# A change to a kernel

A Trainium2 kernel in raw Bass. Each change is traced through the code before it is run; then its result is given, and at the end why.

## The inputs

From the reference program:

~~~python
D_MODEL = 1024
BATCH = 1
SEQ = 1024
DEPTH = 1
DEC_BATCH = 8
DEC_SEQ = 1
PAST_LEN = 1024
PAGE_SIZE = 128
HEAD_DIM = 64
A_HEADS = 8
A_KV_HEADS = 4
A_GROUP = A_HEADS // A_KV_HEADS
D_ATTN = A_HEADS * HEAD_DIM
IDX_HEADS = 8
IDX_DIM = 64
TOPK_MAX = 256
Q_BLOCK = 128
N_BUCKETS = 32
MAX_DISTANCE = 128
H_HEADS = 8
H_KEY = 64
H_VAL = 64
D_HKEY = H_HEADS * H_KEY
D_HGRN = H_HEADS * H_VAL
HG_CHUNK = 64
D_MIX = D_ATTN + D_HGRN
EPS = 1e-6
SPLIT_WIDTHS = (D_ATTN, A_KV_HEADS * HEAD_DIM, A_KV_HEADS * HEAD_DIM, D_ATTN,
                IDX_HEADS * IDX_DIM, IDX_HEADS, IDX_DIM,
                D_HKEY, D_HKEY, D_HGRN, D_HGRN)
D_IN = sum(SPLIT_WIDTHS)
kernel_name = 'hymba_dsa_hgrn2_step'
F32 = jnp.float32
_drawn_inputs = setup_inputs
def setup_inputs(seed: int = 0) -> dict:
    key = jax.random.key(seed)
    ks = jax.random.split(key, 16)
    n_pages = PAST_LEN // PAGE_SIZE
    n_pool = (DEC_BATCH * n_pages * 5) // 4
    nrm = jax.random.normal
    page_table = jax.random.permutation(ks[0], n_pool)[:DEC_BATCH * n_pages]
    page_table = page_table.reshape(DEC_BATCH, n_pages).astype(jnp.int32)
    return {
        'x_prompt': nrm(ks[1], (BATCH, SEQ, D_MODEL), F32),
        'x_sample': nrm(ks[2], (DEC_BATCH, DEC_SEQ, D_MODEL), F32),
        'cache_k': nrm(ks[3], (DEPTH, n_pool, PAGE_SIZE, A_KV_HEADS, HEAD_DIM), F32),
        'cache_v': nrm(ks[4], (DEPTH, n_pool, PAGE_SIZE, A_KV_HEADS, HEAD_DIM), F32),
        'cache_ik': nrm(ks[5], (DEPTH, n_pool, PAGE_SIZE, IDX_DIM), F32),
        'state_hgrn': 0.5 * nrm(ks[6], (DEPTH, DEC_BATCH, H_HEADS, H_KEY, H_VAL), F32),
        'page_table': page_table,
        'rel_bias': 0.5 * nrm(ks[7], (N_BUCKETS, A_HEADS), F32),
        'ln_g': 1.0 + 0.1 * nrm(ks[8], (DEPTH, D_MODEL), F32),
        'w_in': nrm(ks[9], (DEPTH, D_MODEL, D_IN), F32) * D_MODEL ** -0.5,
        'q_norm_g': 1.0 + 0.1 * nrm(ks[10], (DEPTH, HEAD_DIM), F32),
        'k_norm_g': 1.0 + 0.1 * nrm(ks[11], (DEPTH, HEAD_DIM), F32),
        'hgrn_lb': nrm(ks[12], (DEPTH + 1, D_HKEY), F32),
        'hgrn_norm_g': 1.0 + 0.1 * nrm(ks[13], (DEPTH, H_VAL), F32),
        'w_out': nrm(ks[14], (DEPTH, D_MIX, D_MODEL), F32) * D_MIX ** -0.5,
    }
def setup_inputs(seed=0):
    import zlib
    import numpy as np
    out = dict(_drawn_inputs(seed))
    spreads = {}
    factors = {'rel_bias': 3.125, 'q_norm_g': 8.0}
    for name, (base, spread) in spreads.items():
        noise = np.random.default_rng([zlib.crc32(name.encode()), seed]).standard_normal(out[name].shape)
        drawn = base * np.exp(spread * noise) if base else spread * noise
        out[name] = __import__('jax').numpy.asarray(drawn.astype(out[name].dtype))
    for name, factor in factors.items():
        out[name] = (out[name] * factor).astype(out[name].dtype)
    return out
~~~

## The kernel

This version passes the check below. Parts that the changes do not touch are left out, as marked.

~~~python
import numpy as np
import concourse.bass as bass
from concourse import mybir
from contextlib import ExitStack
F32 = mybir.dt.float32
F32R = mybir.dt.float32r
BF16 = mybir.dt.bfloat16
F16 = mybir.dt.float16
I32 = mybir.dt.int32
ACT = mybir.ActivationFunctionType
ALU = mybir.AluOpType
AX = mybir.AxisListType
# ... lines 13 to 15 left out
T = 1024
NT = T // P
SB = 8
TT = T + SB
PAST = 1024
NPG = PAST // P
NPOOL = 80
HD = 64
AH, KVH, IH, HH = 8, 4, 8, 8
NG = HH // 2
SUB = 32
NSUB = P // SUB
TOPK = 256
EPS = 1e-6
NEG = -1e30
# ... lines 31 to 35 left out
ROUNDS = 31
BR = SB * AH
def rows(i):
# ... lines 39 to 63 stand in the diff
IX_JOBS = 5
def jobs(u):
    kind = UNITS[u][0] if u < NU else "out"
    if u == 0:
        return [(x, "T", b, c) for x, b, c in FRONT]
    if u == 1 or u == NU - 1:
        return []
    if u == NU - 2:
# ... lines 72 to 80 left out
JOB0 = [0]
for _u in range(NU + NUO):
    JOB0.append(JOB0[-1] + len(jobs(_u)))
LOWS = JOB0[3]
# ... lines 85 to 87 left out
KEYS_ROWS_AT, SAMPLE_AT, SAMPLE_SUM_AT = 5, 21, 22
def lows_for(t, h):
    chunk = t // 3
# ... lines 91 to 102 stand in the diff
OPREV = [max([m for m in range(y) if OBANK[m] == OBANK[y]], default=-1) for y in range(len(OUTS))]
OEND = [max(y for y, o in enumerate(OUTS) if o[0] == v) + 1 for v in range(NUO)]
STAGED = ("v", "gh", "ga", "q", "k")
HGU = [UNITS.index(("hg", j)) for j in range(NG)]
STG_UNITS = [u for u in range(NU) if UNITS[u][0] in STAGED]
CHUNK0 = [JOB0[u + 2] + 4 for u in HGU]
EVENTS = {}
for _lag, _kind in ((2, "out"), (0, "intra"), (1, "keys")):
    for _j in range(NG):
        for _c in range(NT):
            EVENTS.setdefault(CHUNK0[_j] + _c + _lag, []).append((_kind, _j, _c))
SC0 = {t: sum(P * (x + 1) for x in range(2, t)) for t in range(2, NT)}
SCW = sum(P * (x + 1) for x in range(2, NT))
def hymba_step(nc, x_prompt, x_sample, w_main, w_ix, cache_kt, cache_v, cache_ikt, state, pages,
# ... lines 117 to 119 left out
    with ExitStack() as ctx:
# ... lines 121 to 149 left out
        STAT = sb("x_stats", [4, NT + 1])
# ... lines 151 to 162 left out
        CNT = sb("count", [7])
        NEED = sb("need", [7])
        U = sb("bits_so_far", [7], I32)
        XM = sb("sign_flip", [7], I32)
        CAND = sb("candidate", [7], I32)
        HIT = sb("bit_kept", [7], I32)
        SQK = sb("qk_square_sums", [3, NT + 1, 12])
        SHO = sb("ho_square_sums", [3, NT, 8])
        DE = sb("chunk_decay", [2, NT])
# ... lines 172 to 183 left out
        RS = sb("row_sum", [2, 8])
# ... lines 185 to 192 left out
        QS, KA, KB, _ = over(XR0, ("qT_stack", [AH, TT], F32R), ("kT_high", [KVH, TT], F32R),
# ... lines 194 to 196 left out
        QRS, KRS, _ = over(W0 - 4096, ("q_rows_sample", [512], F32), ("k_rows_sample", [KVH, 2, HD], F32))
# ... lines 198 to 203 left out
        OSM, _ = over(W0 + 16384, ("out_by_head", [SB, UW], F32))
        assert _e <= cur[0]
        S0 = cur[0]
        SC = sb("scores", [SCW])
        SCS = sb("scores_sample", [PAST + 32])
# ... lines 209 to 216 left out
        QR, KR, _ = over(S0 + SCW * 2, ("q_rows", [2, 512], F32), ("k_rows", [2, KVH, 2, HD], F32))
        SQ, _ = over(S0 + SCW * 2, ("square", [512], F32))
        XRS, YST, _ = over(S0 + SCW * 4, ("x_res", [2, UW], F32), ("y_rows", [2, UW], F32))
        MSKS, PTP, _e = over(S0 + SCW * 4, ("mask_sample", [PAST + 16], BF16), ("prob_T", [NPG, BR], F32))
        assert _e <= R0_, (_e, R0_)
        FB, QB, _ = over(R0_, ("decay_log", [T], F32), ("hq", [T], F32))
        PSM, _ = over(cur[0], ("prob_sample", [PAST + 4], F32))
        JK0 = cur[0]
        JK = sb("flag", [PAST + 8], F16)
        CU = sb("flag_count", [PAST + 8], F16)
        IKT2, _ = over(R0_, ("index_keys_T2", [PAST], F32))
        JA, _ = over(JK0, ("square_junk", [D], BF16))
        AGR, _ = over(JK0, ("agate_in", [2, 512], F32))
# ... lines 230 to 236 left out
        HV, HK, QI, ATB, HO, _e = over(I0, ("hv", [NT + 1, 512], F32), ("hk", [T], F32), ("q_decayed", [T], F32),
                               ("intra", [2, 2, P], F32), ("ho_rows", [NT, P], F32))
        QD, _ = over(_e - NT * P * 4, ("q_decayed_ref", [T], F32))
        assert _e <= cur[0], (_e, cur[0])
        AO, PB, _e = over(I0, ("attn_out", [NT + 1, 512], F32), ("prob", [3, T], F32))
        QPD, JKS, CUS, _ = over(I0, ("q_padded", [2, SB, BR], F32), ("flag_sample", [PAST + 8], F16),
                                ("flag_count_sample", [PAST + 8], F16))
        assert _e <= cur[0]
        TRF, ANT, _ = over(cur[0], ("causal_add_f", [P], F32), ("antidiagonal", [P], F32))
# ... lines 246 to 249 left out
        KT = sb("k_ref", [NT * SUB * 10])
# ... lines 251 to 260 left out
        IQP, _ = over(ST_OFF + 2048, ("iq_padded", [4, BR], F32))
# ... lines 262 to 292 left out
        OH, REL, _ = over(ST_OFF, ("bucket_of_distance", [UL], F32), ("rel_bias", [AH], F32))
        def row0(i):
            return min(i, NT) * P
# ... lines 296 to 301 stand in the diff
        for n in range(2 * SB):
# ... lines 303 to 311 stand in the diff
            SIDE.setdefault(VALUES_AT[b], []).append(("values", b))
        for m, v in HIGH_AT.items():
            SIDE.setdefault(m, []).append(("weights", v))
        for x, m in enumerate(MIX_AT):
            SIDE.setdefault(m - 2, []).append(("mix_rows", x))
            SIDE.setdefault(m, []).append(("mix", x))
        for y, m in enumerate(OUT_AT):
            SIDE.setdefault(m, []).append(("out", y))
            SIDE.setdefault(m + 1, []).append(("residual", y))
# ... lines 321 to 325 left out
        def inverse_root(eng, link, out, x, tmp, done=None):
# ... lines 327 to 336 left out
        def load_weights(sp, u):
            w = width(u)
            for h in range(2):
                n = 2 * u + h
                ge(sp, s["weights_low_ready"], n - 1)
                src = w_ix[h] if u == UIX else w_main[u if u < UIX else u - 1, h]
                sp.dma_start(WR[:, h, :, 0:w], src).then_inc(s[f"weights_in{h}"], 16)
        def split_w(gp, u):
            w = width(u)
            for h in range(2):
                gp.wait_ge(s["weights_high_ready"], 2 * u + h + 1)
                gp.tensor_tensor(WL[:, u % 2, 4 * h:4 * h + 4, 0:w], WR[:, h, :, 0:w],
                                 f(WH[:, u % 2, 4 * h:4 * h + 4, 0:w]), ALU.subtract)\
                    .then_inc(s["weights_low_ready"], 1)
        def load_rows(sp, i):
            sl = i % 2
            if i < 2:
                for x in range(4):
                    sp.wait_ge(s[f"rows_out{x}"], QOUT[x])
                sp.wait_ge(s["masks_ready"], 6)
# ... lines 357 to 363 left out
        def load_sample_rows(sp):
            sp.wait_ge(s["weights_low_ready"], 2 * NU)
# ... lines 366 to 372 left out
        def load_key_pages(sp, n):
            b, first, x = n % SB, n // SB * 4, key_buffer(n)
            if n == 0:
                sp.wait_ge(s["weights_low_ready"], 2 * NU)
            elif n < 3:
                sp.wait_ge(s["job_done"], JOB0[NU])
            elif n == 3:
                sp.wait_ge(s["sample_q_transposed"], 1)
                sp.wait_ge(s["new_key_products_ready"], 1)
# ... lines 382 to 389 left out
        def sp_last_unit(sp, q):
# ... lines 391 to 401 left out
            if q == 8:
                sp.wait_ge(s["bias_table_out"], 16)
                sp.wait_ge(s["prep_done"], NG)
                sp.dma_start(BRAW[:, :, :], bass.AP(d_ut, 0, [[1, P], [UL, AH], [1, NEAR]])).then_inc(s["bias_in"], 16)
            if q == 15:
                sp.wait_ge(s["chunk_output_copied"], NT * NG)
                sp.dma_start(d_ho[0:T, (NG - 1) * P:NG * P].rearrange("(c s) n -> s c n", s=P), HO[:, :, :])\
                    .then_inc(s["ho_out"], 16)
                sp.wait_ge(s["state_updated"], NT * NG)
                for hh in range(2):
# ... lines 412 to 417 stand in the diff
            def load_value_pages(b):
                x = b % 4
                if b < 2:
                    sp.wait_ge(s["sample_hgrn_ready"], 1)
                    sp.wait_ge(s["sample_state_out"], 32)
                elif b < 4:
                    sp.wait_ge(s["sample_keys_done"], 16)
                else:
                    sp.wait_ge(s["sample_values_done"], b - 3)
                pages_ = [sp.value_load(PT_[0:1, b * NPG + g:b * NPG + g + 1], min_val=0, max_val=NPOOL - 1)
                          for g in range(NPG)]
                for g, page in enumerate(pages_):
                    sp.dma_start(VP[x][:, g, :], cache_v[bass.ds(page, 1)].rearrange("a k n -> (a k) n"))\
                        .then_inc(s[f"value_pages_in{x}"], 16)
            def load_mix(x):
                i = ORDER[x]
                ge(sp, s["mix_transposed"], 2 * (x - 1))
                ge(sp, s["mix_attn_ready"], x - 1)
                for dst, src in ((HOR, d_ho), (HGR, d_gh), (AGR, d_ga)):
                    sp.dma_start(dst[0:rows(i), x % 2, :], src[row0(i):row0(i) + rows(i), :])\
                        .then_inc(s[f"mix_in{x % 2}"], 16)
# ... lines 439 to 447 left out
            def store_y(y):
                sp.wait_ge(s["y_ready"], y + 1)
                sp.dma_start(y_part(y, y_prompt, y_sample), YST[0:rows(ORDER[OUTS[y][1]]), y % 2, :])\
                    .then_inc(s[f"y_out{y % 2}"], 16)
                if y + 2 < len(OUTS):
                    load_res(y + 2)
            store_keys(sp, NT - 1)
            for n in range(1, 2 * SB):
                load_key_pages(sp, n)
                if n == 4:
                    sp.dma_start(S0T[:, :, :, :], state.rearrange("a k b j v -> (a k) b j v")).then_inc(s["states_in"], 16)
                    sp.wait_ge(s["hv_out"], 32)
                    for hh in range(2):
                        sp.dma_start(VBT[hh * HD:(hh + 1) * HD, :, :, :].rearrange("p b j v -> p (b j) v"),
                                     bass.AP(d_hv, hh * HD, [[0, HD], [P, SB * NG], [1, HD]])).then_inc(s["states_in"], 16)
                if n == 14:
                    sp.wait_ge(s["sample_state_ready"], 1)
                    for hh in range(2):
# ... lines 466 to 492 stand in the diff
            for kv in range(KVH):
                sp.dma_start(d_ao.rearrange("b (k g d) -> k g b d", g=2, d=HD)[kv],
                             OSM[2 * kv:2 * kv + 2, :, kv * HD:(kv + 1) * HD]).then_inc(s["sample_attn_out"], 16)
            load_mix(2)
            sp.wait_ge(s["sample_attn_out"], 16 * KVH)
            sp.dma_start(AO[0:SB, NT, :], d_ao).then_inc(s["sample_attn_in"], 16)
            load_mix(3)
            load_weights(sp, NU + 1)
# ... lines 501 to 518 stand in the diff
            sp.wait_ge(s["k_out0"], 16 * 4)
            sp.wait_ge(s["k_out1"], 16 * 4)
            sp.wait_ge(s["early_outputs_stored"], 48)
            sp.wait_ge(s["y_out0"], len(OUTS) * 8)
            sp.wait_ge(s["y_out1"], len(OUTS) * 8)
            sp.wait_ge(s["sample_state_out"], 32)
            sp.wait_ge(s["final_state_out"], 32)
        def gp_tail(gp, link):
            def roots(t):
                x, out, tmp = (t[:, k, :, :].rearrange("p i h -> p (i h)") for k in (0, 1, 2))
                link(gp.tensor_scalar(x, x, 1.0 / HD, EPS, ALU.mult, ALU.add))
                inverse_root(gp, link, out, x, tmp)
            def sample_state():
# ... lines 532 to 536 left out
                gp.tensor_tensor(S0T[:, :, :, :], S0T[:, :, :, :], VBT[:, :, :, :], ALU.add).then_inc(s["sample_state_ready"], 1)
# ... lines 538 to 545 left out
            def gain(x):
                r = rows(ORDER[x])
                gp.wait_ge(s[f"mix_in{x % 2}"], 48 * (x // 2 + 1))
                hg = HGR[0:r, x % 2, :].rearrange("p (h d) -> p h d", d=HD)
                gp.tensor_tensor(hg, hg, rep(HNG[0:r, :], HH), ALU.mult).then_inc(s["gate_ready"], 1)
# ... lines 551 to 558 left out
            gp.wait_ge(s["chunk_output_ready"], NT * NG)
            gp.memset(QPD[:, :, :, :], 0.0).then_inc(s["sample_q_cleared"], 1)
            sample_state()
            gp.wait_ge(s["chunk_output_copied"], NT * NG)
# ... lines 563 to 566 left out
            gp.tensor_scalar(HOSM[0:BR, :], HOSM[0:BR, :], MN[0:BR, 1:2], 0.0, ALU.mult, ALU.add).then_inc(s["sample_hgrn_normed"], 1)
# ... lines 568 to 585 left out
        def act_bias(act):
            act.wait_ge(s["bias_in"], 16)
            act.wait_ge(s["intra_products_ready"], NT * NG)
# ... lines 589 to 596 left out
        def act_tail(act, link, high_w):
            def sample(kind, b):
# ... lines 599 to 613 left out
                elif kind == "values":
                    act.wait_ge(s["sample_values_done"], b + 1)
                    act.activation(OSM[0:SB, b, :], ps(6, UW, SB, o=b % 2 * UW), ACT.Copy).then_inc(s["sample_out_copied"], 1)
                elif kind == "mask" and b == 2:
                    act.wait_ge(s["sample_max_ready"], 1)
                    act.activation(PSM[0:BR, 0:PAST + 1], PSM[0:BR, 0:PAST + 1], ACT.Exp, scale=HD ** -0.5,
                                   bias=SMS[0:BR, 1:2], accum_out=SMS[0:BR, 2:3]).then_inc(s["sample_exp_ready"], 1)
# ... lines 621 to 626 left out
            act.wait_ge(s["ho_out"], 16 * NG)
            for m in range(NA + 1):
                if m < NA:
# ... lines 630 to 633 left out
                    act.activation(PB[:, m % 3, 0:w], ps(2 * (m % 2), w), ACT.Exp, scale=HD ** -0.5, bias=NB[:, h:h + 1],
                                   accum_out=RS[:, t % 2, h:h + 1]).then_inc(s["probs_ready"], 1)
# ... lines 636 to 649 left out
        def dve_mask(dve, link, k, r, sc, w, flag, total, out):
            thr = CAND[0:r, k:k + 1].bitcast(F32)
            link(dve.tensor_scalar(flag[0:r, 0:w], sc, thr, None, ALU.is_equal))
            link(dve.tensor_tensor_scan(total[0:r, 0:w], flag[0:r, 0:w], flag[0:r, 0:w], 0.0, ALU.add, ALU.max))
            link(dve.scalar_tensor_tensor(total[0:r, 0:w], total[0:r, 0:w], NEED[0:r, k:k + 1], flag[0:r, 0:w],
                                          ALU.is_le, ALU.mult))
            link(dve.scalar_tensor_tensor(flag[0:r, 0:w], sc, thr, total[0:r, 0:w], ALU.is_gt, ALU.add))
            dve.tensor_scalar(out, flag[0:r, 0:w], -1.0, -NEG, ALU.add, ALU.mult).then_inc(s["masks_ready"], 1)
# ... lines 658 to 662 left out
            dve.tensor_tensor(q, q, bc(SQK[:, 1, i, 0:AH], HD), ALU.mult).then_inc(s["dve_chain"], 1)
# ... lines 664 to 676 left out
        def sample_round(dve, link, b, flag):
            if b == 0:
                link(dve.tensor_scalar(flag, SCS[0:SB, 0:PAST + 1], 0.0, None, ALU.is_ge, ALU.add, accum_out=CNT[0:SB, 6:7]))
                link(dve.tensor_scalar(XM[0:SB, 6:7], CNT[0:SB, 6:7], float(TOPK), -1.0, ALU.is_lt, ALU.mult))
            link(dve.scalar_tensor_tensor(CAND[0:SB, 6:7], U[0:SB, 6:7], BITI[0:SB, b:b + 1], XM[0:SB, 6:7],
                                          ALU.bitwise_or, ALU.bitwise_xor))
            link(dve.tensor_scalar(flag, SCS[0:SB, 0:PAST + 1], CAND[0:SB, 6:7].bitcast(F32), None,
                                   ALU.is_ge, ALU.add, accum_out=CNT[0:SB, 6:7]))
            link(dve.tensor_scalar(HIT[0:SB, 6:7], CNT[0:SB, 6:7], float(TOPK), BITF[0:SB, b:b + 1],
                                   ALU.is_ge, ALU.mult))
            link(dve.tensor_tensor(U[0:SB, 6:7], U[0:SB, 6:7], HIT[0:SB, 6:7], ALU.bitwise_or))
# ... lines 688 to 697 left out
        def dve_builds(dve, link, chain):
            dve.wait_ge(s["job_copied"], JOB0[UNITS.index(("q", 1)) + 1])
            x, out, tmp = (SQK[:, k, :, :].rearrange("p i h -> p (i h)") for k in (0, 1, 2))
            link(dve.tensor_scalar(x, x, 1.0 / HD, EPS, ALU.mult, ALU.add))
            link(dve.tensor_scalar(out.bitcast(I32), x.bitcast(I32), -0.5, 1597463007.0, ALU.mult, ALU.add))
            for n in range(3):
                link(dve.tensor_tensor(tmp, out, out, ALU.mult))
                link(dve.scalar_tensor_tensor(tmp, tmp, -0.5, x, ALU.mult, ALU.mult))
# ... lines 706 to 712 stand in the diff
                if i + 2 < NT:
                    dve_norm(dve, link, chain, i + 2)
# ... lines 715 to 719 left out
        def dve_tail(dve, link):
# ... lines 721 to 744 left out
            def sample(kind, b):
                if kind == "queries":
# ... lines 747 to 751 left out
                    dve.reduce_sum(SN[0:SB, :], SQ[0:SB, :].rearrange("p (h d) -> p h d", d=HD), axis=AX.X)\
                        .then_inc(s["new_key_products_ready"], 1)
                elif kind == "new_key":
                    dve.wait_ge(s["new_key_spread"], 1)
# ... lines 756 to 769 stand in the diff
                    else:
                        dve.wait_ge(s["sample_logits_ready"], 1)
                    dve.tensor_copy(PSM[0:BR, b * 512:(b + 1) * 512], ps(6, 512, BR)).then_inc(s["sample_half_copied"], 1)
                elif kind == "mask":
                    dve.wait_ge(s["sample_mask_spread"], b + 1)
                    if b < 2:
                        dve.wait_ge(s["sample_half_copied"], 2)
                        c = slice(b * 512, (b + 1) * 512)
                        dve.tensor_tensor(PSM[0:BR, c], PSM[0:BR, c], ps(6, 512, BR), ALU.add).then_inc(s["sample_half_masked"], 1)
# ... lines 779 to 835 left out
        def pe_build(pe, i):
            pe.wait_ge(s["qk_normed"], i + 1)
            if i == 0:
                pe.wait_ge(s["job_copied"], JOB0[LAST])
# ... lines 840 to 847 left out
        def pe_tail(pe):
            def scores(m):
                t, h = tile(m), m % AH
                w = P * (t + 1)
                if m == 0:
                    pe.wait_ge(s["job_copied"], JOB0[NU])
                    pe.wait_ge(s["bias_low_ready"], 1)
                    pe.wait_ge(s["masks_ready"], 6)
# ... lines 856 to 877 left out
            def transposes(m):
# ... lines 879 to 881 left out
                else:
                    pe.wait_ge(s["chunk_output_copied"], NT * NG)
                    pe.wait_ge(s["state_part_decayed"], NT * NG)
# ... lines 885 to 887 left out
            def values(m):
                t, h = tile(m), m % AH
                evacuated(m)
                if m == 0:
                    pe.wait_ge(s["values_in"], 16)
                    pe.wait_ge(s["intra_copied"], NT * NG)
# ... lines 894 to 928 left out
            def sample(kind, b):
# ... lines 930 to 984 left out
                elif kind == "values":
# ... lines 986 to 993 left out
                    pe.matmul(dst, PN[0:SB, AH * b:AH * (b + 1)], VN[0:SB, :], start=False, stop=True)\
                        .then_inc(s["sample_values_done"], 1)
# ... lines 996 to 1017 left out
        def _(sp):
# ... lines 1019 to 1047 left out
            for u in range(3, NU):
# ... lines 1049 to 1052 left out
                for q, (v, form, i, c) in enumerate(jobs(u)):
# ... lines 1054 to 1062 left out
                    if kind in STAGED:
# ... lines 1064 to 1070 left out
                        sp.dma_start(dst, STG[0:rows(i), staged % 4, :]).then_inc(s[f"rows_out{staged % 4}"], 16)
# ... lines 1072 to 1076 left out
                if u - 3 in HGU[:NG - 1]:
                    j = HGU.index(u - 3)
                    ge(sp, s["chunk_output_copied"], NT * (j + 1))
                    sp.dma_start(d_ho[0:T, j * P:(j + 1) * P].rearrange("(c s) n -> s c n", s=P), HO[:, :, :])\
                        .then_inc(s["ho_out"], 16)
            sp_tail(sp)
        @block.gpsimd
        def _(gp):
            chain = [0]
            def link(ins):
                chain[0] += 1
                ins.then_inc(s["gp_chain"], 1)
                gp.wait_ge(s["gp_chain"], chain[0])
# ... lines 1090 to 1093 left out
            def prep(j):
# ... lines 1095 to 1097 left out
                b4 = FB[:, :].rearrange("p (n t) -> p n t", t=SUB)
                ref = b4[:, :, SUB // 2 - 1]
                ge(gp, s["ho_out"], 16 * j)
                gp.tensor_tensor(QD[:, :].rearrange("p (n t) -> p n t", t=SUB), b4, bc(ref, SUB), ALU.subtract)
                b8 = FB[:, :].rearrange("p (c t) -> p c t", t=P)
                o = 0
                for i in range(NSUB):
                    w = SUB * (i + 1)
                    gp.tensor_tensor(KT[:, o:o + NT * w].rearrange("p (c t) -> p c t", t=w),
                                     bc(ref[:, i:NT * NSUB:NSUB], w), b8[:, :, 0:w], ALU.subtract)
# ... lines 1108 to 1116 stand in the diff
                    w = SUB * (i + 1)
                    kt = KT[:, o:o + NT * w].rearrange("p (c t) -> p c t", t=w)
# ... lines 1119 to 1121 left out
            def chunk(kind, j, c):
# ... lines 1123 to 1126 left out
                elif kind == "keys":
                    gp.wait_ge(s["state_part_decayed"], n + 1)
                    gp.tensor_tensor(TMP[:, n % 2, :], TMP[:, n % 2, :], BM[:, :], ALU.mult).then_inc(s["state_part_masked"], 1)
                else:
# ... lines 1131 to 1133 left out
                    gp.tensor_tensor(ST[:, j, :], ST[:, j, :], TMP[:, n % 2, :], ALU.add).then_inc(s["state_updated"], 1)
# ... lines 1135 to 1146 left out
            split_w(gp, 0)
            split_w(gp, 1)
            gp.wait_ge(s["page_rows_in"], 32)
            link(gp.tensor_scalar(PGX[:, :], PGX[:, :], float(HD), 0.0, ALU.mult, ALU.add))
            link(gp.tensor_tensor(PGX[:, :], PGX[:, :], ROWN[:, :], ALU.add))
            for bp in range(3):
                load_index_keys(bp)
# ... lines 1154 to 1160 stand in the diff
                        gp.wait_ge(s["index_scores_added"], 24 + 4 * (t - 1))
                        diag = SC[:, SC0[t] + P * t:SC0[t] + P * (t + 1)]
                        gp.affine_select(out=diag, in_=diag, compare_op=ALU.is_ge, fill=UNSEEN, base=0,
                                         pattern=[[-1, P]], channel_multiplier=1).then_inc(s["index_scores_causal"], 1)
                    load_index_keys(3)
                if u == 4:
                    gp.wait_ge(s["sample_index_ready"], 1)
# ... lines 1168 to 1181 left out
        def _(act):
            chain = [0]
            def link(ins):
                chain[0] += 1
                ins.then_inc(s["act_chain"], 1)
                act.wait_ge(s["act_chain"], chain[0])
            def squares(i):
# ... lines 1189 to 1191 left out
                act.activation(JA[0:r, :], x_buf(i)[0:r], ACT.Square,
                               accum_out=STAT[0:r, 0, i:i + 1]).then_inc(s["x_squares_ready"], 1)
# ... lines 1194 to 1199 left out
            def high_w(u):
# ... lines 1201 to 1203 left out
                elif NU > u > 2:
                    act.wait_ge(s["job_done"], JOB0[u - 1])
                elif u == NU:
                    act.wait_ge(s["sample_values_done"], SB)
                elif u == NU + 1:
                    act.wait_ge(s["sample_values_done"], SB)
                    act.wait_ge(s["sample_attn_out"], 16 * KVH)
                elif u > NU + 1:
                    act.wait_ge(s["out_done"], OEND[u - NU - 2])
# ... lines 1213 to 1216 left out
            def prep_log(j):
                act.wait_ge(s["job_copied"], JOB0[HGU[j] + 1])
                if j == 0:
                    act.wait_ge(s["lb_terms_ready"], 2)
                c = slice(j, j + 1)
                act.activation(KSS[:, j, :], FS[:, j, :], ACT.Identity, scale=NOML[:, c], bias=OML[:, c])
# ... lines 1223 to 1234 stand in the diff
                    last = act.activation(QT[r, hh, :], QD[r, :], ACT.Copy)
                last.then_inc(s["q_by_head_ready"], 1)
            def chunk(kind, j, c):
# ... lines 1238 to 1251 left out
                else:
# ... lines 1253 to 1257 left out
                    for hh in range(2):
                        act.activation(ps(4, HD, o=P + hh * HD), ps(4, HD, o=hh * HD), ACT.Square, scale=HD ** -0.5,
                                       accum_out=SHO[:, 0, c, 2 * j + hh:2 * j + hh + 1])
                    act.activation(HO[:, c, :], ps(4, P), ACT.Copy, scale=HD ** -0.5).then_inc(s["chunk_output_copied"], 1)
            staged = [0]
            def evac(unit, q):
# ... lines 1264 to 1304 left out
                elif kind in STAGED:
# ... lines 1306 to 1309 left out
                    if kind in ("q", "k"):
                        h0 = AH if kind == "k" else a * 4
                        for h in range(4):
                            last = act.activation(ps(bank, HD, r, o=UW + h * HD), ps(bank, HD, r, o=h * HD), ACT.Square,
                                                  accum_out=SQK[0:r, 0, i, h0 + h:h0 + h + 1])
# ... lines 1315 to 1344 left out
            act.activation(RI[:, 0:1], CNT[:, 0:1], ACT.Square)
# ... lines 1346 to 1353 left out
            for i in range(6, NT + 1):
                squares(i)
# ... lines 1356 to 1361 stand in the diff
                    if n < 4:
                        high_x(1 + n // 2, range(4 * (n % 2), 4 * (n % 2) + 4))
# ... lines 1364 to 1367 left out
                    if n == JOB0[2]:
# ... lines 1369 to 1371 left out
                    if n == SAMPLE_SUM_AT:
                        act.wait_ge(s["early_outputs_stored"], 32)
                        act.wait_ge(s["sample_index_done"], 4)
# ... lines 1375 to 1380 stand in the diff
                        act_bias(act)
                    if n in BUILD_AT:
# ... lines 1383 to 1390 stand in the diff
            chain = [0]
            def link(ins):
                chain[0] += 1
                ins.then_inc(s["dve_chain"], 1)
                dve.wait_ge(s["dve_chain"], chain[0])
            dve.memset(STAT[:, 0, :], 1.0)
            dve.memset(SQK[:, 0, :, :], 1.0)
            dve.memset(CNT[:, :], 0.0)
            dve.memset(U[:, :], 0).then_inc(s["init_dve"], 1)
# ... lines 1400 to 1421 left out
            def constants():
# ... lines 1423 to 1426 left out
                dve.tensor_scalar(OML[:, :], LB[:, :], -1.0, 1.0, ALU.mult, ALU.add).then_inc(s["lb_terms_ready"], 1)
                dve.tensor_scalar(NOML[:, :], LB[:, :], 1.0, -1.0, ALU.mult, ALU.add).then_inc(s["lb_terms_ready"], 1)
# ... lines 1429 to 1444 left out
            def add_scores(m):
                t, h = ITEMS[m]
                w = P * (t + 1)
                sc = SC[:, SC0[t]:SC0[t] + w]
                dve.wait_ge(s["index_relu_ready"], m + 1)
                if h == 0:
                    ins = dve.tensor_scalar(sc, RB[:, m % 2, 0:w], IW[:, t, h:h + 1], None, ALU.mult)
                else:
                    dve.wait_ge(s["index_scores_added"], m)
                    ins = dve.scalar_tensor_tensor(sc, RB[:, m % 2, 0:w], IW[:, t, h:h + 1], sc, ALU.mult, ALU.add)
                ins.then_inc(s["index_scores_added"], 1)
            def index_weights():
                dve.wait_ge(s["index_weights_spread"], 1)
                dve.wait_ge(s["const_in"], CONSTS_IN)
                link(dve.tensor_tensor(HMT[0:BR, :], ps(7, IH, BR), HM[0:BR, 0:8], ALU.mult))
# ... lines 1460 to 1465 stand in the diff
            def search():
                dve.wait_ge(s["index_scores_causal"], 6)
                count(lambda k: 0.0, ALU.is_ge, chain[0])
                chain[0] += 6
                link(dve.tensor_scalar(XM[:, 0:6], CNT[:, 0:6], float(TOPK), -1.0, ALU.is_lt, ALU.mult))
            tiles = [(t - 2, SC[:, SC0[t]:SC0[t] + P * (t + 1)], P * (t + 1)) for t in range(2, NT)]
            def count(threshold, op, done):
                for k, sc, w in tiles:
                    dve.tensor_scalar(JK[:, 0:w], sc, threshold(k), None, op, ALU.add,
                                      accum_out=CNT[:, k:k + 1]).then_inc(s["dve_chain"], 1)
                    dve.wait_ge(s["dve_chain"], done + k + 1)
            def rounds(a, b):
                start = chain[0]
                with dve.Fori(a, b) as it:
                    done = (it - a) * 9 + start
                    dve.scalar_tensor_tensor(CAND[:, 0:6], U[:, 0:6], BITI[:, bass.ds(it, 1)], XM[:, 0:6],
                                             ALU.bitwise_or, ALU.bitwise_xor).then_inc(s["dve_chain"], 1)
                    dve.wait_ge(s["dve_chain"], done + 1)
                    count(lambda k: CAND[:, k:k + 1].bitcast(F32), ALU.is_ge, done + 1)
                    dve.tensor_scalar(HIT[:, 0:6], CNT[:, 0:6], float(TOPK), BITF[:, bass.ds(it, 1)],
                                      ALU.is_ge, ALU.mult).then_inc(s["dve_chain"], 1)
                    dve.wait_ge(s["dve_chain"], done + 8)
                    dve.tensor_tensor(U[:, 0:6], U[:, 0:6], HIT[:, 0:6], ALU.bitwise_or).then_inc(s["dve_chain"], 1)
                    dve.wait_ge(s["dve_chain"], done + 9)
                chain[0] = start + 9 * (b - a)
# ... lines 1491 to 1494 left out
            def masks():
# ... lines 1496 to 1499 left out
                for k, sc, w in tiles:
                    dve_mask(dve, link, k, P, sc, w, JK, CU, MSK[:, SC0[k + 2]:SC0[k + 2] + w])
                    dve.wait_ge(s["masks_ready"], k + 1)
# ... lines 1503 to 1510 left out
            for u in (0, 2, 3):
                for q, (v, form, i, c) in enumerate(jobs(u)):
                    n = JOB0[u] + q
# ... lines 1514 to 1517 left out
                    if n == JOB0[2]:
                        constants()
                    for m in ITEMS_AT.get(n, ()):
                        if m == 0:
# ... lines 1522 to 1536 stand in the diff
        @block.tensor
        def _(pe):
# ... lines 1539 to 1547 left out
            def chunk(kind, j, c):
# ... lines 1549 to 1551 left out
                if kind == "intra":
# ... lines 1553 to 1563 left out
                    pe.transpose(ps(bank, P, o=256), KT[:, o + c * P:o + (c + 1) * P], IDN[:, :]).then_inc(s["intra_products_ready"], 1)
# ... lines 1565 to 1673 left out
def _columns():
    q, k, v, ga, iq, ix, hq, hf, hi, gh = 0, 512, 768, 1024, 1536, 2048, 2120, 2632, 3144, 3656
    part = {"iq": iq, "hv": hi, "q": q, "k": k, "v": v, "gh": gh, "ga": ga}
    out = []
    for kind, a in UNITS:
# ... lines 1679 to 1714 left out
def kernel(**inputs):
# ... lines 1716 to 1742 left out
    for name, a in data.items():
        a = np.ascontiguousarray(a)
        arrays[f"in_{name}"] = a
        args.append(nc.dram_tensor(f"in_{name}", a.shape, mybir.dt.from_np(a.dtype), kind="ExternalInput").ap())
    for i, shape in enumerate(_OUTS):
        args.append(nc.dram_tensor(f"out_{i}", shape, F32, kind="ExternalOutput").ap())
# ... lines 1749 to 1751 left out
~~~

## The check

Each version is built for the chip and then run in the instruction-level simulator with its race detector on. The run must end, and the outputs must be finite and agree with the reference within bounds. A version can fail by a data race, a semaphore race, a deadlock, NaN or inf, wrong values, a read of memory that it has not written, or a refusal by the build. The simulator fills memory that was never written with NaN and refuses most reads of bytes that still belong to an earlier tile.

## Change 1, to the kernel above

~~~diff
--- before.py
+++ after.py
@@ -39,25 +39,23 @@
     return P if i < NT else SB
 CHUNKS = [(0, 384), (384, 384), (768, 264)]
 UNITS = [("ix", 0), ("iq", 0), ("iq", 1), ("gh", 0), ("hg", 0), ("hv", 0), ("hv", 1),
-         ("hg", 1), ("k", 0), ("q", 0), ("hg", 2), ("q", 1), ("v", 0),
-         ("hg", 3), ("gh", 1), ("ga", 0), ("ga", 1)]
+         ("hg", 1), ("k", 0), ("q", 0), ("hg", 2), ("q", 1), ("gh", 1),
+         ("hg", 3), ("v", 0), ("ga", 0), ("ga", 1)]
 NU = len(UNITS)
 LATE = 6
 NUO = D // UW
 UIX = UNITS.index(("ix", 0))
 XW = IH + HD
 KEYS_AT = [-1] + [1 + int(0.8 * n) for n in range(1, 2 * SB)]
-EARLY = 6
-ROUNDS_AT = [int(r / 1.5) for r in range(ROUNDS - EARLY)]
 HGRN_AT = KEYS_AT[-1] + 1
-MASK_AT = [ROUNDS_AT[-1] + 1 + c for c in range(3)]
+MASK_AT = [HGRN_AT + 1 + c for c in range(3)]
 SOFT_AT = MASK_AT[-1]
-VALUES_AT = [SOFT_AT + 6 + b for b in range(4)] + [SOFT_AT + 11 + 2 * b for b in range(4)]
+VALUES_AT = [SOFT_AT + x for x in (6, 7, 8, 9, 11, 12, 14, 15)]
 SHARED_FROM = SOFT_AT
 ORDER = [7, 6, 5, 4, 3, NT, 2, 1, 0]
-MIX_AT = [38, 40, 42, 43, 45, 47, 53, 60]
-OUT_AT = [43, 45, 46, 48, 50, 52, 55, 57, 59, 61, 63]
-HIGH_AT = {38: 0, 47: 1}
+MIX_AT = [34, 36, 38, 40, 44, 46, 52, 60]
+OUT_AT = [41, 43, 45, 47, 48, 50, 51, 53, 55, 56, 58, 60, 62]
+HIGH_AT = {34: 0, 44: 1}
 def width(u):
     return XW if u == UIX else UW
 FRONT = [(0, 0, 0), (1, 0, 0), (1, 1, 0), (0, 0, 1), (0, 0, 2), (1, 0, 1), (1, 1, 1), (1, 0, 2), (1, 1, 2)]
@@ -91,12 +89,12 @@
     return max(IX_JOBS, (3, 7, 9)[chunk] if h < 4 else JOB0[2] + 2 * chunk + 2)
 LAST = NU - 2
 BIAS_AT = JOB0[LAST] + 13
-ROWS_AT = JOB0[LAST - 1] + 7
+ROWS_AT = JOB0[LAST - 1] + 1
 BUILD_AT = {JOB0[LAST] + q: i for q, i in ((4, 0), (6, 1), (8, 2), (10, 3), (12, 4), (14, 5), (16, 6), (17, 7))}
 BANK = [n % 4 if n < JOB0[LAST] else (n - JOB0[LAST]) % 2 for n in range(JOB0[NU])]
 PREV = [max([m for m in range(n) if BANK[m] == BANK[n]], default=-1) for n in range(JOB0[NU])]
-OUTS = [(0, x) for x in range(7)] + [(1, 0), (1, 1), (1, 2), (0, 7), (1, 3), (1, 4), (1, 5), (0, 8)]
-OUTS += [(1, x) for x in range(6, NT + 1)]
+OUTS = [(0, x) for x in range(6)] + [(1, 0), (1, 1), (0, 6), (1, 2), (1, 3), (1, 4), (0, 7)]
+OUTS += [(1, 5), (1, 6), (1, 7), (0, 8), (1, 8)]
 OUTS += [(v, x) for v in (2, 3) for x in range(NT + 1)]
 IN_LOOP = len(OUT_AT)
 OBANK = [(1, 3)[y % 2] if y < IN_LOOP else (0, 2, 1, 3)[(y - IN_LOOP) % 4] for y in range(len(OUTS))]
@@ -296,6 +294,8 @@
         ALLS = [sum(1 for g in range((NT + 1) * len(STG_UNITS)) if g % 4 == x) * 16 for x in range(4)]
         QOUT = [sum(1 for g in range((NT + 1) * (STG_UNITS.index(UNITS.index(("q", 1))) + 1)) if g % 4 == x) * 16
                 for x in range(4)]
+        VOUT = [sum(1 for g in range((NT + 1) * (STG_UNITS.index(UNITS.index(("v", 0))) + 1)) if g % 4 == x) * 16
+                for x in range(4)]
         NA = NT * AH
         SIDE = {-1: [("queries", 0)], 0: [("new_key", 0)], HGRN_AT: [("hgrn", 0)],
                 SOFT_AT + 4: [("probs_T", 0)], SOFT_AT + 5: [("prob_new", 0)]}
@@ -303,9 +303,8 @@
             SIDE.setdefault(KEYS_AT[n], []).append(("keys", n))
             if n % SB == SB - 1:
                 SIDE[KEYS_AT[n]].append(("logits", n // SB))
-        for r, m in enumerate(ROUNDS_AT):
-            SIDE.setdefault(m, []).append(("round", EARLY + r))
-        SIDE[ROUNDS_AT[-1]].append(("sample_mask", 0))
+        for m in range(5):
+            SIDE.setdefault(1 + m, []).append(("sample_mask", m))
         for c, m in enumerate(MASK_AT):
             SIDE.setdefault(m, []).append(("mask", c))
         for b in range(SB):
@@ -412,6 +411,8 @@
                     sp.dma_start(s_prompt[0, 0].rearrange("(j a) k v -> a k j v", a=2)[hh],
                                  ST[hh * HD:(hh + 1) * HD, :, hh * HD:(hh + 1) * HD]).then_inc(s["final_state_out"], 16)
                 sp.wait_ge(s["chunk_output_ready"], NT * NG)
+                for x in range(4):
+                    sp.wait_ge(s[f"rows_out{x}"], VOUT[x])
                 sp.dma_start(VT[:, :, :], v_prompt[0, 0].rearrange("(t p) h d -> p t (h d)", p=P)).then_inc(s["values_in"], 16)
                 sp.dma_start(VN[0:SB, :], v_sample[:, :, 0].rearrange("a b h d -> (a b) (h d)")).then_inc(s["new_values_in"], 16)
         def sp_tail(sp):
@@ -466,27 +467,23 @@
                         sp.dma_start(s_sample[0].rearrange("b (j a) k v -> a k (b j) v", a=2)[hh],
                                      S0T[hh * HD:(hh + 1) * HD, :, :, :].rearrange("p b j v -> p (b j) v"))\
                             .then_inc(s["sample_state_out"], 16)
+            for x in range(4):
+                sp.wait_ge(s[f"rows_out{x}"], ALLS[x])
+            sp.wait_ge(s["ho_out"], 16 * NG)
+            sp.wait_ge(s["k_out0"], 16 * 4)
+            sp.wait_ge(s["k_out1"], 16 * 4)
+            load_mix(0)
+            load_mix(1)
             for b in range(4):
                 load_value_pages(b)
             sp.wait_ge(s["sample_hgrn_normed"], 1)
             sp.dma_start(d_ho[T:TT, :].rearrange("b (h v) -> (b h) v", v=HD), HOSM[0:BR, :]).then_inc(s["ho_out"], 16)
-            sp.wait_ge(s["masks_ready"], 6)
-            sp.wait_ge(s["ho_out"], 16 * NG)
-            for x in range(4):
-                sp.wait_ge(s[f"rows_out{x}"], ALLS[x])
+            for b in range(4, SB):
+                load_value_pages(b)
+            sp.wait_ge(s["sample_values_done"], SB - 1)
+            load_weights(sp, NU)
             sp.wait_ge(s["sample_probs_transposed"], 1)
             sp.wait_ge(s["new_prob_diag_ready"], 1)
-            load_value_pages(4)
-            sp.wait_ge(s["new_key_products_ready"], 1)
-            sp.wait_ge(s["k_out0"], 16 * 4)
-            sp.wait_ge(s["k_out1"], 16 * 4)
-            load_mix(0)
-            load_value_pages(5)
-            load_mix(1)
-            load_value_pages(6)
-            load_value_pages(7)
-            sp.wait_ge(s["sample_values_done"], SB)
-            load_weights(sp, NU)
             load_res(0)
             load_res(1)
             sp.wait_ge(s["sample_out_copied"], SB)
@@ -501,18 +498,19 @@
             load_mix(4)
             sp.wait_ge(s["ho_out"], 16 * (NG + 1))
             load_mix(5)
-            load_mix(6)
             store_y(0)
             store_y(1)
+            load_mix(6)
+            store_y(2)
             load_mix(7)
-            store_y(2)
             store_y(3)
-            load_mix(8)
             store_y(4)
+            load_weights(sp, NU + 2)
             store_y(5)
             store_y(6)
-            load_weights(sp, NU + 2)
-            for y in range(7, len(OUTS)):
+            store_y(7)
+            load_mix(8)
+            for y in range(8, len(OUTS)):
                 if y == OEND[1]:
                     load_weights(sp, NU + 3)
                 store_y(y)
@@ -706,7 +704,7 @@
                 link(dve.scalar_tensor_tensor(out, tmp, 1.5, out, ALU.add, ALU.mult))
             dve_norm(dve, link, chain, 0)
             dve_norm(dve, link, chain, 1)
-            for b in range(EARLY):
+            for b in range(23, ROUNDS):
                 sample_round(dve, link, b, JK[0:SB, 0:PAST + 1])
             for i in range(NT):
                 dve_build(dve, i)
@@ -756,14 +754,22 @@
                     link(dve.tensor_tensor(HMT[0:BR, :], ps(7, AH, BR), HM[0:BR, 0:8], ALU.mult))
                     link(dve.reduce_sum(IWC[0:BR, :], HMT[0:BR, :], axis=AX.X))
                     dve.tensor_tensor(SMS[0:BR, 3:4], IWC[0:BR, :], ps(7, 1, BR, o=8), ALU.add).then_inc(s["new_key_score_ready"], 1)
-                elif kind == "round":
-                    sample_round(dve, link, b, JKS[0:SB, 0:PAST + 1])
                 elif kind == "sample_mask":
-                    link(dve.tensor_tensor(CAND[0:SB, 6:7], U[0:SB, 6:7], XM[0:SB, 6:7], ALU.bitwise_xor))
-                    link(dve.tensor_scalar(JKS[0:SB, 0:PAST + 1], SCS[0:SB, 0:PAST + 1], CAND[0:SB, 6:7].bitcast(F32), None,
-                                           ALU.is_gt, ALU.add, accum_out=CNT[0:SB, 6:7]))
-                    link(dve.tensor_scalar(NEED[0:SB, 6:7], CNT[0:SB, 6:7], -1.0, float(TOPK), ALU.mult, ALU.add))
-                    dve_mask(dve, link, 6, SB, SCS[0:SB, 0:PAST + 1], PAST + 1, JKS, CUS, MSKS[0:SB, 0:PAST + 1])
+                    flag, total = JKS[0:SB, 0:PAST + 1], CUS[0:SB, 0:PAST + 1]
+                    sc, thr = SCS[0:SB, 0:PAST + 1], CAND[0:SB, 6:7].bitcast(F32)
+                    if b == 0:
+                        link(dve.tensor_tensor(CAND[0:SB, 6:7], U[0:SB, 6:7], XM[0:SB, 6:7], ALU.bitwise_xor))
+                        link(dve.tensor_scalar(flag, sc, thr, None, ALU.is_gt, ALU.add, accum_out=CNT[0:SB, 6:7]))
+                        link(dve.tensor_scalar(NEED[0:SB, 6:7], CNT[0:SB, 6:7], -1.0, float(TOPK), ALU.mult, ALU.add))
+                    elif b == 1:
+                        link(dve.tensor_scalar(flag, sc, thr, None, ALU.is_equal))
+                    elif b == 2:
+                        link(dve.tensor_tensor_scan(total, flag, flag, 0.0, ALU.add, ALU.max))
+                    elif b == 3:
+                        link(dve.scalar_tensor_tensor(total, total, NEED[0:SB, 6:7], flag, ALU.is_le, ALU.mult))
+                    else:
+                        link(dve.scalar_tensor_tensor(flag, sc, thr, total, ALU.is_gt, ALU.add))
+                        dve.tensor_scalar(MSKS[0:SB, 0:PAST + 1], flag, -1.0, -NEG, ALU.add, ALU.mult).then_inc(s["masks_ready"], 1)
                 elif kind == "logits":
                     if b == 0:
                         dve.wait_ge(s["sample_keys_done"], SB)
@@ -1108,9 +1114,13 @@
                     o += NT * w
                 gp.tensor_tensor(DE[:, 1, :], b8[:, :, P - 1], ref[:, NSUB - 1:NT * NSUB:NSUB], ALU.subtract)
                 gp.tensor_scalar(DE[:, 0, :], b8[:, :, P - 1], 1.0, 0.0, ALU.mult, ALU.add).then_inc(s["exponents_ready"], 1)
-                gp.wait_ge(s["exponentials_ready"], j + 1)
+                gp.wait_ge(s["exponentials_ready"], 3 * j + 1)
                 gp.tensor_tensor(QD[:, :], QD[:, :], QB[:, :], ALU.mult).then_inc(s["q_decayed_ready"], 1)
+                gp.wait_ge(s["exponentials_ready"], 3 * j + 2)
                 gp.tensor_tensor(QI[:, :], QI[:, :], QB[:, :], ALU.mult)
+                if HGU[j] + 3 < NU:
+                    split_w(gp, HGU[j] + 3)
+                gp.wait_ge(s["exponentials_ready"], 3 * j + 3)
                 k8 = HK[:, :].rearrange("p (c t) -> p c t", t=P)
                 o = 0
                 for i in range(NSUB):
@@ -1154,7 +1164,7 @@
             split_w(gp, 2)
             gp.wait_ge(s["const_in"], CONSTS_IN)
             for u in range(2, NU):
-                if u + 1 < NU:
+                if u + 1 < NU and u - 2 not in HGU:
                     split_w(gp, u + 1)
                 if u == 3:
                     for t in range(2, NT):
@@ -1223,12 +1233,17 @@
                 act.activation(FS[:, j, :], FS[:, j, :], ACT.Identity, scale=OML[:, c], bias=LB[:, c])
                 act.activation(HK[:, :], FB[:, :], ACT.Identity, scale=NOML[:, c], bias=OML[:, c])
                 act.activation(FB[:, :], FB[:, :], ACT.Ln, scale=OML[:, c], bias=LB[:, c]).then_inc(s["decay_logs_ready"], 1)
-            def prep_exp(j):
-                act.wait_ge(s["exponents_ready"], j + 1)
-                act.activation(QD[:, :], QD[:, :], ACT.Exp)
-                act.activation(QI[:, :], FB[:, :], ACT.Exp)
-                act.activation(KT[:, :], KT[:, :], ACT.Exp)
-                act.activation(DE[:, :, :], DE[:, :, :], ACT.Exp).then_inc(s["exponentials_ready"], 1)
+            def prep_exp(j, part):
+                if part == 0:
+                    act.wait_ge(s["exponents_ready"], j + 1)
+                    last = act.activation(QD[:, :], QD[:, :], ACT.Exp)
+                elif part == 1:
+                    last = act.activation(QI[:, :], FB[:, :], ACT.Exp)
+                else:
+                    act.activation(KT[:, :], KT[:, :], ACT.Exp)
+                    last = act.activation(DE[:, :, :], DE[:, :, :], ACT.Exp)
+                last.then_inc(s["exponentials_ready"], 1)
+            def prep_heads(j):
                 act.wait_ge(s["q_decayed_ready"], j + 1)
                 for hh in range(2):
                     r = slice(hh * HD, hh * HD + HD)
@@ -1356,6 +1371,8 @@
             for u in (0, *range(2, NU)):
                 if 1 < u < NU - 1:
                     high_w(u + 1)
+                if u - 2 in HGU:
+                    prep_exp(HGU.index(u - 2), 2)
                 for q in range(len(jobs(u))):
                     n = JOB0[u] + q
                     evac(u, q)
@@ -1375,6 +1392,10 @@
                         act.activation(RSM[0:BR, :], ps(4, PAST + 1, BR), ACT.Relu).then_inc(s["sample_index_relu"], 1)
                     if u - 1 in HGU and q == 1:
                         prep_log(HGU.index(u - 1))
+                    if u - 1 in HGU and q in (6, 7):
+                        prep_exp(HGU.index(u - 1), q - 6)
+                    if u - 2 in HGU and q == 1:
+                        prep_heads(HGU.index(u - 2))
                     for event in EVENTS.get(n, ()):
                         chunk(*event)
                     if n == BIAS_AT:
@@ -1383,8 +1404,6 @@
                         if n == JOB0[NU] - 1:
                             act.activation(RI[:, 0:1], IDN[:, 0:1], ACT.Exp)
                         act_query_tile(act, BUILD_AT[n])
-                if u - 1 in HGU:
-                    prep_exp(HGU.index(u - 1))
             act_tail(act, link, high_w)
         @block.vector
         def _(dve):
@@ -1460,6 +1479,9 @@
                 link(dve.reduce_sum(IWC[0:BR, :], HMT[0:BR, :], axis=AX.X))
                 dve.tensor_scalar(WSEL[0:BR, :], HM[0:BR, 8:16], IWC[0:BR, 0:1], None, ALU.mult)\
                     .then_inc(s["index_weights_selected"], 1)
+            def sample_rounds(a, b):
+                for n in range(a, b):
+                    sample_round(dve, link, n, JK[0:SB, 0:PAST + 1])
             def sample_scores():
                 dve.wait_ge(s["sample_index_summed"], 1)
                 dve.tensor_copy(SCS[0:SB, 0:PAST + 1], ps(4, PAST + 1, SB)).then_inc(s["sample_index_ready"], 1)
@@ -1522,15 +1544,18 @@
                             index_weights()
                         add_scores(m)
             search()
-            rounds(0, 3)
+            rounds(0, 7)
             sample_scores()
+            sample_rounds(0, 2)
             scan(0)
-            rounds(3, 15)
+            rounds(7, 19)
             scan(1)
-            rounds(15, 26)
+            rounds(19, 30)
+            sample_rounds(2, 4)
             scan(2)
-            rounds(26, ROUNDS)
+            rounds(30, ROUNDS)
             masks()
+            sample_rounds(4, 23)
             scan(3)
             dve_builds(dve, link, chain)
             dve_tail(dve, link)
~~~

### Trace

1. The hunks in order.
   - `UNITS`: `v` and `gh1` swap places, to indices 14 and 12. `ROUNDS_AT` is dropped. `MASK_AT`, `VALUES_AT`, `MIX_AT`, `OUT_AT` and `HIGH_AT` are re-timed.
   - `ROWS_AT` moves from `+7` to `+1`; `OUTS` is reordered.
   - `VOUT` is added, and `SIDE` gets five `sample_mask` parts.
   - SP: a `rows_out` wait before the `VT` load. In `sp_tail`, `load_mix(0)` and `load_mix(1)` move ahead of all value pages, and the waits on `sample_probs_transposed` and `new_prob_diag_ready` move after them. `load_weights` and `store_y` are reordered.
   - DVE: sample rounds are spread among `rounds`, `scan`, `masks` and `dve_builds`; `sample_mask` is split over `JKS`, `CUS`, `CAND`, `NEED`, `MSKS`.
   - GpSimd and ACT: `prep_exp` is split in three with `exponentials_ready` counted `3*j+1..3`, `prep_heads` is new, and `split_w(HGU[j]+3)` moves inside `prep`.

2. Unit order. `HGU` = 4, 7, 10, 13 as before; `STG_UNITS` = 3, 8, 9, 11, 12, 14, 15, 16. `VOUT` counts `9 * (5+1)` = 54 stores, so 14, 14, 13, 13 per slot, times 16. The v stores precede the last unit's stores on SP. Can later `ga` increments meet this wait early? The Trainium skill's DMA page says that two DMAs in flight on one semaphore can fill each other's count. The printed pool has four `STG` slots, one semaphore each, and a slot can take new rows only after its store has left. The evacuation's wait is not printed, and `QOUT` already rests on the same shape. Nothing printed shows a fault.

3. `OUTS`: 6 + 2 + 1 + 3 + 1 + 3 + 1 + 1 = 18 entries cover `(0,0..8)` and `(1,0..8)` once each; 36 in all. `OUT_AT` has 13 entries, and `IN_LOOP` follows from its length. Closes.

4. `prep_exp` against `prep`. For j=3: `HGU`=13; parts 0 and 1 run in unit 14 at q=6 and 7, part 2 at the start of unit 15, `prep_heads` at unit 15 q=1. `CHUNK0[3] = JOB0[15] + 4`, so the heads come first. Increments on ACT come in the order 3j+1, 3j+2, 3j+3. GpSimd sits at `split_w(16)` between the second and third wait; it needs `weights_high_ready`, which `high_w(u + 1)` at u=15 gives before `prep_exp(3, 2)`. For j=0: `split_w(7)` needs `high_w(7)`, issued at u=6 before part 2. The loop's own `split_w(u+1)` is skipped for u=6, 9, 12, 15, so each unit is split once. No cycle here.

5. Sample rounds. Trips: 0–1, 2–3, 4–22, then `range(23, ROUNDS)` = 23–30 in `dve_builds`; 31 in all, each once. `SCS` is filled by `sample_scores()` before trip 0. They share `JK` with `count` on DVE, and each instruction is linked. `CNT[0:SB,6:7]` is a column apart from `0:6`. Does `chain[0]` stay true around `rounds`? It sets `start + 9*(b-a)`, and the sample links add to it outside the loop. Closes.

6. `sample_mask` parts at m=1..5. `KEYS_AT[15]` = 1 + 12 = 13, so `HGRN_AT`=14, `MASK_AT` = 15, 16, 17 and `SOFT_AT`=17. `MSKS` is ready at m=5, before the masks. `JKS` starts 4096 bytes into `I0`, `CUS` ends at 8240: `AO` rows 2 to 4, while the first tile is t=7. The write times for those rows lie far later. Closes.

7. `load_mix(0)`. It is fully printed: `ge(sp, s["mix_transposed"], 2 * (x - 1))` and `ge(sp, s["mix_attn_ready"], x - 1)` carry non-positive values for x=0 and zero for x=1, so they hold nothing back. It then writes `HOR`, `HGR`, `AGR`. Where is `AGR`? `over(JK0, ("agate_in", [2, 512], F32))`: 4096 bytes from `JK0`. Who else has those bytes? `JK` and `CU`, 2064 bytes each. Their DVE readers end in `dve_builds`, and `load_key_pages` at n=3 waits on `new_key_products_ready`, which DVE gives afterwards. That part closes.

8. But the printed lines also give `PSM, _ = over(cur[0], ("prob_sample", [PAST + 4], F32))`, directly followed by `JK0 = cur[0]`. `over` is given an explicit base and the next `sb` for `JK` takes that address, so `PSM` starts at `JK0` too and has 1028 * 4 = 4112 bytes. `AGR[:, 0, :]` is `PSM` columns 0–511, and `AGR[:, 1, :]` is columns 512–1023, on partitions including 0–63.

9. When is `PSM` live? DVE copies half 0 at the `logits` event of `KEYS_AT[7]` = 1 + int(5.6) = 6, half 1 at m=13, adds the masks at m=15 and 16, ACT exponentiates it at about m=17, and `probs_T` reads it at `SOFT_AT + 4` = 21. The old `sp_tail` waited on `sample_probs_transposed` before `load_mix(0)`, which covers all of this.

10. Do the waits now before `load_mix(0)` cover it? `rows_out` ≥ `ALLS`: staged rows. `ho_out` ≥ `16*NG`: prompt state outputs, already awaited at the start of `act_tail`. `k_out0`, `k_out1`: cache key outputs. Before them, the key page loads (buffer waits partly unprinted; at most they follow key products) and n=14's `sample_state_ready`, which GpSimd gives before `sample_hgrn_normed`. Loading page set 15 must itself precede the last keys, hence the second `logits`. None follows the mask adds, the exponential or the transpose of `PSM`.

11. Is there a backward dependence making the DMA safe? The sample pipeline does not wait on `mix_in0` before filling `PSM` in any printed line; `gain` waits on it only for the gate. So the DMA into `PSM` columns 0–511 can be issued before m=13, with half 0 already copied and still to be masked, and `load_mix(1)` can land across the m=13 copy. DMA writes and DVE or ACT accesses have no semaphore between them. The value pages formerly between gave no cover either, and now come afterwards.

12. Remaining SP order. Value pages 4–7 wait on `sample_values_done` 1 to 4, then `load_weights(NU)` on 7; these depend on the probabilities and weights of compute engines, with no printed wait back on a later SP item. `load_res` still follows `sample_probs_transposed`, so `MSKS` under `XRS` is covered.

13. Weighing: the unit order, split exponentials and sample rounds hold on the printed lines. The gate rows loaded over live `PSM` are unordered with its writes and reads on any schedule, the removed cover being the moved wait. A race detector should report this before wrong sample values reach the comparison. The forecast is a data race on the `JK0` bytes; the one reservation is that left-out lines might separate the two buffers.

Verdict before the run: it fails with a data race (chance of passing: 8 in 100).

### Result

The version failed with a data race.

~~~text
RaceCondition: Single-core race (core 0)
READ(scores_sample_119) without proper synchronization with prior op WRITE(scores_sample_119) which is DVE instruction #226, but this READ is only synchronized with DVE instructions through #225.
Prior Instruction I-5414 : DVE TensorCopy wait:S[sample_index_summed]>=1 out=[dt.float32@scores_sample_119_set:[[1056, 8], [1, 1025]]] in=[dt.float32@psum_set+2048:[[4096, 8], [1, 1025]]]  update:S[sample_index_ready]++1
Current Instruction I-5415 : DVE TensorScalarPtr out=[dt.float16@flag_136_set:[[1032, 8], [1, 1025]], dt.float32@count_69_set+6:[[7, 8], [1, 1]]] in=[dt.float32@scores_sample_119_set:[[1056, 8], [1, 1025]], 0] op0=AluOpType.is_ge reverse0=False op1=AluOpType.add reverse1=False apply_transpose=False is_tensor_scalar_addr=False is_scalar_tensor_tensor=False is_tensor_tensor_scan=False negate_second_output=False  update:S[dve_chain]++1
~~~

## Trying a fix

DVE copy I-5414 writes SCS, which is scores_sample, and increments only sample_index_ready. The change now runs sample_rounds(0, 2) directly after sample_scores(), so the flag comparison I-5415 of trip 0 reads SCS with no wait. The message gives #226 as the copy and says that the read is synchronized only through #225; dve_chain never counts the copy. A wait on sample_index_ready inside sample_scores() supplies the order. A second slip is the one that steps 7 to 11 found: AGR and PSM both start at JK0, so load_mix(0) and load_mix(1) must follow sample_probs_transposed. Both loads and the two probability waits go before value pages 4 to 7, keeping the gate rows ahead of those pages.

~~~diff
--- before.py
+++ after.py
@@ -473,16 +473,16 @@
             sp.wait_ge(s["k_out0"], 16 * 4)
             sp.wait_ge(s["k_out1"], 16 * 4)
-            load_mix(0)
-            load_mix(1)
             for b in range(4):
                 load_value_pages(b)
             sp.wait_ge(s["sample_hgrn_normed"], 1)
             sp.dma_start(d_ho[T:TT, :].rearrange("b (h v) -> (b h) v", v=HD), HOSM[0:BR, :]).then_inc(s["ho_out"], 16)
+            sp.wait_ge(s["sample_probs_transposed"], 1)
+            sp.wait_ge(s["new_prob_diag_ready"], 1)
+            load_mix(0)
+            load_mix(1)
             for b in range(4, SB):
                 load_value_pages(b)
             sp.wait_ge(s["sample_values_done"], SB - 1)
             load_weights(sp, NU)
-            sp.wait_ge(s["sample_probs_transposed"], 1)
-            sp.wait_ge(s["new_prob_diag_ready"], 1)
             load_res(0)
             load_res(1)
@@ -1486,4 +1486,5 @@
                 dve.wait_ge(s["sample_index_summed"], 1)
                 dve.tensor_copy(SCS[0:SB, 0:PAST + 1], ps(4, PAST + 1, SB)).then_inc(s["sample_index_ready"], 1)
+                dve.wait_ge(s["sample_index_ready"], 1)
             def search():
                 dve.wait_ge(s["index_scores_causal"], 6)
~~~

The copy's own increment now gates trip 0. The two probability waits precede both gate loads and still precede load_res(0), so PSM and MSKS are covered. The probabilities are due at steps 21 and 22, the first values at 23 and the first mix at 34, so no cycle shows. No tile or count changes. The main risk is another fault behind the first, likely in left-out buffer bases or in the wait for SB - 1 before load_weights. Chance of passing: 70 in 100.

The patched version passed the check.

The run confirms that the patched version passes the check; it was not run on a chip. The Vector engine's wait cures the reported fault; directly after the call of `sample_scores()` it would do as well. The run does not prove the first hunk, which no run tested alone. That hunk gives up part of the change: `load_mix(0)` and `load_mix(1)` no longer go ahead of value pages 0 to 3 and the probability waits, though they still go ahead of value pages 4 to 7.

## Why change 1 failed

In the kernel before the change, the same copy was followed by `scan(0)` and `rounds(3, 15)`. The first sample round came only in `dve_builds`, after many `dve_chain` waits on later Vector instructions.

The deciding rule is on the Trainium skill's VectorE page: the DRAIN does not make a same-engine read-after-write safe. Whether a chip would read stale scores here is not shown: the page's measured cases were a `[P,1]` scalar operand and a tile's tail.

The trace in hindsight. The outcome was reached by a wrong cause. Step 13 decided it, on the gate rows loaded over `PSM`; the race reported was on the scores.

Step 5 is false where it says that `SCS` is filled by `sample_scores()` before trip 0. The copy is issued before trip 0, but its completion is not awaited. "Each instruction is linked" holds for the rounds themselves and not for the copy, so the step does not close. Step 13 is false where "sample rounds hold on the printed lines".

The `PSM` overlap of steps 8 to 11 is not settled by the runs: the failing run stopped earlier, and the patched version passed with both places mended. It is likely a real second race, since `PSM` and `AGR` share their base in the printed lines and nothing printed orders the loads after the last use.

Step 10 also misnames `ho_out`: it counts the stores into `d_ho`, of which the first `16 * NG` cover the prompt's `HO` rows, while the prompt state outputs count on `final_state_out`. Step 11 is very likely false where it says that the value pages gave no cover: before the change `load_value_pages(4)` stood ahead of `load_mix(0)` and waited on `sample_values_done` for 1, an increment that the tensor engine gives at step 25, after the `probs_T` event of step 23. Step 10 rested partly on left-out key-buffer waits, step 2 on the left-out evacuation wait.

To carry over. When a consumer is moved directly behind its producer on the same Vector queue, check that a wait on the producer's own increment or an explicit drain stands before the read; a producer outside the linked chain may have been covered only by the waits on later Vector instructions that used to stand between.
